# A change to a kernel

A Trainium2 kernel in raw Bass. Each change is traced through the code before it is run; then its result is given, and at the end why.

## The inputs

From the reference program:

~~~python
D_MODEL = 2048
BATCH = 1
SEQ = 128
DEPTH = 1
DEC_BATCH = 1
DEC_SEQ = 512
PAST_LEN = 128
GRID_W = 64
RW_HEADS = 16
RW_HEAD = 64
RW_DIM = RW_HEADS * RW_HEAD
DECAY_LORA = 64
AAA_LORA = 64
GATE_LORA = 128
RW_LN_EPS = 64e-5
HG_HEADS = 8
HG_DK = 128
HG_DV = 128
HG_KDIM = HG_HEADS * HG_DK
HG_VDIM = HG_HEADS * HG_DV
HG_CHUNK = 32
N_EXPERTS = 16
EXPERT_FF = 1024
CAPACITY_FACTOR = 2
NORM_EPS = 1e-6
N_MOD = 6
RW_COLS = 3 * RW_DIM + 2 * DECAY_LORA + 2 * AAA_LORA + GATE_LORA
HG_COLS = 3 * HG_KDIM + 2 * HG_VDIM
GATE_COLS = 2 * D_MODEL
IN_COLS = RW_COLS + HG_COLS + GATE_COLS
kernel_name = 'hybrid_rwkv7_hgrn2_ecmoe_diffusion_step'
_drawn_inputs = setup_inputs
def setup_inputs(seed: int = 0) -> dict:
    key = jax.random.key(seed)
    ks = iter(jax.random.split(key, 32))
    nrm = lambda shape, scale: jax.random.normal(next(ks), shape, jnp.float32) * scale
    uni = lambda shape, lo, hi: jax.random.uniform(next(ks), shape, jnp.float32, lo, hi)
    D = D_MODEL
    return {
        'x_prompt': nrm((BATCH, SEQ, D), 1.0),
        'x_sample': nrm((DEC_BATCH, DEC_SEQ, D), 1.0),
        'c': nrm((DEC_BATCH, D), 1.0),
        'state_rwkv': nrm((DEC_BATCH, DEPTH, 2, RW_HEADS, RW_HEAD, RW_HEAD), 0.5),
        'state_hgrn': nrm((DEC_BATCH, DEPTH, 2, HG_HEADS, HG_DK, HG_DV), 0.5),
        'c_ctx': nrm((D,), 1.0),
        'norm1_g': 1.0 + nrm((DEPTH, D), 0.02),
        'norm2_g': 1.0 + nrm((DEPTH, D), 0.02),
        'final_norm_g': 1.0 + nrm((D,), 0.02),
        'ada_w': nrm((DEPTH, D, N_MOD * D), D ** -0.5),
        'ada_b': nrm((DEPTH, N_MOD * D), 0.02),
        'w_in': nrm((DEPTH, D, IN_COLS), D ** -0.5),
        'rw_mu': uni((DEPTH, 2, RW_COLS), 0.0, 0.5),
        'rw_w0': uni((DEPTH, 2, RW_DIM), -5.0, 1.0),
        'rw_w2': nrm((DEPTH, 2, DECAY_LORA, RW_DIM), 0.5 * DECAY_LORA ** -0.5),
        'rw_a0': nrm((DEPTH, 2, RW_DIM), 0.5),
        'rw_a2': nrm((DEPTH, 2, AAA_LORA, RW_DIM), 0.5 * AAA_LORA ** -0.5),
        'rw_g2': nrm((DEPTH, GATE_LORA, RW_DIM), GATE_LORA ** -0.5),
        'rw_k_k': 0.85 + nrm((DEPTH, RW_DIM), 0.05),
        'rw_k_a': 1.0 + nrm((DEPTH, RW_DIM), 0.05),
        'rw_r_k': nrm((DEPTH, RW_HEADS, RW_HEAD), 0.1),
        'rw_ln_w': 1.0 + nrm((DEPTH, RW_DIM), 0.05),
        'rw_ln_b': nrm((DEPTH, RW_DIM), 0.02),
        'hg_lb': nrm((DEPTH + 1, 2, HG_KDIM), 1.0),
        'hg_norm_g': 1.0 + nrm((DEPTH, HG_VDIM), 0.02),
        'w_br_rwkv': nrm((DEPTH, RW_DIM, D), RW_DIM ** -0.5),
        'w_br_hgrn': nrm((DEPTH, HG_VDIM, D), HG_VDIM ** -0.5),
        'w_out': nrm((DEPTH, D, D), D ** -0.5),
        'moe_router': nrm((DEPTH, D, N_EXPERTS), D ** -0.5),
        'moe_w_gate': nrm((DEPTH, N_EXPERTS, D, EXPERT_FF), D ** -0.5),
        'moe_w_up': nrm((DEPTH, N_EXPERTS, D, EXPERT_FF), D ** -0.5),
        'moe_w_down': nrm((DEPTH, N_EXPERTS, EXPERT_FF, D), EXPERT_FF ** -0.5),
    }
def setup_inputs(seed=0):
    import zlib
    import numpy as np
    out = dict(_drawn_inputs(seed))
    spreads = {}
    factors = {'state_rwkv': 16.63,
     'state_hgrn': 8.0,
     'norm1_g': 2.673,
     'norm2_g': 3.02,
     'final_norm_g': 8.193,
     'rw_ln_w': 3.312,
     'rw_ln_b': 17.669,
     'hg_norm_g': 5.307}
    for name, (base, spread) in spreads.items():
        noise = np.random.default_rng([zlib.crc32(name.encode()), seed]).standard_normal(out[name].shape)
        drawn = base * np.exp(spread * noise) if base else spread * noise
        out[name] = jnp.asarray(drawn.astype(out[name].dtype))
    for name, factor in factors.items():
        out[name] = (out[name] * factor).astype(out[name].dtype)
    return out
~~~

## The kernel

This version passes the check below. Parts that the changes do not touch are left out, as marked.

~~~python
from contextlib import ExitStack, contextmanager
import math
import concourse.bass as bass
from concourse import mybir
P = 128
D = 2048
KT = D // P
NS, NP = 512, 128
T = NS + NP
TT = T // P
GRID_W = 64
RW_HEADS, RW_DIM = 16, 1024
PAIRS = RW_HEADS // 2
L = 64
NCH = T // L
BL = L // 2
HG_HEADS = 8
# ... lines 18 to 31 left out
AX_X = mybir.AxisListType.X
# ... lines 33 to 37 left out
    before = nc.snapshot_sems()
# ... lines 39 to 46 left out
def stage_modulation(nc, I, S):
    with ExitStack() as ctx:
# ... lines 49 to 58 left out
        part = [sb(f"part{i}", [P, 512]) for i in range(2)]
        cond, pick = S["cond"], S["pick"]
        ps = ctx.enter_context(nc.psum_tensor("psA", [P, 8, 512], F32))
# ... lines 62 to 108 left out
        def _(pool):
            C = S["consts"]
# ... lines 111 to 133 left out
        def _(pe):
# ... lines 135 to 154 left out
            def fold(n):
# ... lines 156 to 158 left out
                for c in range(4):
                    at = 8 * (n % 2) + 2 * c
                    mm = nc.tensor.matmul(ps[:, 3, at:at + 2], part[n % 2][:, c * P:(c + 1) * P], pick[:, :], start=True, stop=True)
# ... lines 162 to 178 left out
        def _(act):
            act.wait_ge(s_ptab, 3)
            nc.scalar.activation(th[:, :], S["ptab"][:, 0, C_S:C_S + 2 * KT], ACT.Tanh, scale=0.5).then_inc(s_th, 1)
            def copy(n):
# ... lines 183 to 185 left out
                nc.scalar.activation(part[n % 2][:, :], ps[:, n % BANKS, :], ACT.Copy).then_inc(s_part, 1)
# ... lines 187 to 194 left out
            nc.scalar.activation(std[:, :], ssq[:, :], ACT.Sqrt, scale=1.0 / D, bias=S["consts"]["eps"][:, 0:1]).then_inc(s_std, 1)
# ... lines 196 to 198 left out
        def _(dve):
# ... lines 200 to 218 left out
            for i in range(4):
                js = slice(4 * i, 4 * i + 4)
                dve.wait_ge(s_mod, 2 * i + 2)
                for m in range(2):
                    c = KT * m + 4 * i
                    ins = nc.vector.tensor_tensor(modT[:, c:c + 4, :], ps[:, 3, 8 * m:8 * m + 8].rearrange("p (n s) -> p n s", s=2),
# ... lines 225 to 246 left out
def make_masks(nc, pool, s_m, C):
# ... lines 248 to 271 left out
    link(nc.gpsimd.memset(C["ci"][:, :], 0.0))
    for h in range(2):
        link(nc.gpsimd.affine_select(out=C["ci"][L * h:L * h + L, :], in_=C["ci"][L * h:L * h + L, :],
# ... lines 275 to 295 left out
def stage_lora(nc, I, S):
    with ExitStack() as ctx:
# ... lines 298 to 302 left out
        ps = ctx.enter_context(nc.psum_tensor("psL", [P, 8, 512], F32))
# ... lines 304 to 325 left out
        def _(act):
            for i in range(3):
                act.wait_ge(s_p, i + 1)
                nc.scalar.activation(as_halves(raw[:, i, :]), half_view(ps, 2 * i), ACT.Copy).then_inc(s_raw, 1)
            act.wait_ge(s_mix, 1)
            nc.scalar.activation(lora[:, 0, :], lora[:, 0, :], ACT.Tanh).then_inc(s_th, 1)
            nc.scalar.activation(lora[:, 2, :], lora[:, 2, :], ACT.Tanh, scale=0.5).then_inc(s_th, 1)
# ... lines 333 to 349 left out
def stage_rwkv(nc, I, O, S):
    with ExitStack() as ctx:
        sb = lambda name, shape, dt=F32: ctx.enter_context(nc.sbuf_tensor(name, shape, dt))
        C = S["consts"]
        sems = {}
        def sem(name):
            if name not in sems:
                sems[name] = nc.alloc_semaphore("rw_" + name)
            return sems[name]
# ... lines 359 to 362 left out
        t1, t2, t3, t4, t5 = (sb(f"t{i}", [P, T]) for i in range(1, 6))
        lor = sb("lorasum", [P, 2, 2, T])
        gate = [sb(f"gate{i}", [P, T]) for i in range(2)]
        t6, t7, t8 = (raw[:, i, :] for i in range(3))
        pp, dp, tot = sb("pp", [P, 15]), sb("dp", [P, 9]), sb("tot", [P, NCH])
        both = range(2)
        KR, BK = ([sb(f"{n}{d}", [P, NCH, 2, L]) for d in both] for n in ("KR", "BK"))
        Bc, Kc, Ak, Rb, Rk = ([sb(f"{n}{d}", [P, NCH, L]) for d in both] for n in ("Bc", "Kc", "Ak", "Rb", "Rk"))
        X = [sb(f"X{d}", [P, NCH, 3, L]) for d in both]
        etot = [sb(f"etot{d}", [P, NCH]) for d in both]
        Sc = [sb(f"Sc{d}", [P, 2, L]) for d in both]
        Ec, nR, cSA = ([sb(f"{n}{d}", [P, L]) for d in both] for n in ("Ec", "nR", "cSA"))
        Vn = sb("Vn", [P, NCH, L])
        s0 = sout = sb("s0", [P, 2, L])
        ps = ctx.enter_context(nc.psum_tensor("psR", [P, 8, 512], F32))
        block = ctx.enter_context(nc.Block())
        g2, lora, ci = [S["lw"][:, i] for i in range(2)], S["lora"], C["ci"]
        blockones = C["bd"][:, 0].rearrange("p g l -> p (g l)")
        def cols(b, n, width, at=0):
            return ps[:, b, at:at + n * width].rearrange("p (c l) -> p c l", l=width)
        order = [[c if c < 8 else c for c in range(NCH)], [7 - j for j in range(8)] + [9, 8]]
        HALVES = ((0, 5), (5, 5))
        UNITS, LEV = len(HALVES), 5
        quarter = [slice(BL * i, BL * i + BL) for i in range(4)]
        column = [slice(BL * (i % 2), BL * (i % 2) + BL) for i in range(4)]
        near = [[2 * h + d for h in range(2)] for d in both]
        far = near[::-1]
        flat = lambda d, c: X[d][:, c].rearrange("p m l -> p (m l)")
        YT = X[0][:, :, 1, :].rearrange("p c (g l) -> p c g l", g=2)
        INV = 2 * UNITS * (LEV - 1)
        def tile_source(n):
            if n < 3:
                return n * RW_DIM
            r, i = divmod(n - 3, 7)
            return GATE0 + (4 * r + i) * P if i < 4 else (i - 4) * RW_DIM + (r + 1) * P
        TILES = 3 + 7 * PAIRS - 3
        TILE = 2 * KT
        first_gate = lambda r: 3 + 7 * r
        inv_copied = lambda r, q: r * INV + q + 1
        inv_added = lambda r, q: r * INV + q + 1 - 2 * UNITS
        @block.sync
        def _(sp):
            win = I["w_in"][0].rearrange("(k p) n -> p k n", p=P)
            for n in range(3, TILES):
                sp.wait_ge(sem("tile_done"), n - SLOTS + 1)
                c = tile_source(n)
                sp.dma_start(w[n % SLOTS][:, :, :], win[:, :, c:c + P]).then_inc(S["rw_in"][n % SLOTS], 16)
                if n >= 8 and (n - 8) % 7 == 0 and (n - 8) // 7 + 1 < PAIRS:
                    r = (n - 8) // 7 + 1
                    if r >= 2:
                        sp.wait_ge(sem("gate_sums"), r - 1)
                        sp.wait_ge(sem("lora_sums"), 2 * r - 2)
                    lora_weights(sp, I, S, r)
            for i in (2, 0, 1):
                n = TILES + (i - TILES) % SLOTS
                sp.wait_ge(sem("tile_done"), n - SLOTS + 1)
                c = HG0 + i * HG_DIM
                sp.dma_start(w[i][:, :, :], win[:, :, c:c + P]).then_inc(S["hg_in"][i], 16)
        @block.gpsimd
        def _(pool):
            for r in range(PAIRS):
                if r:
                    pool.wait_ge(sem("final_out"), 32 * r)
                for d in both:
                    pool.dma_start(s0[:, d, :], I["state_rwkv"][0, 0, d].rearrange("h v k -> (h v) k")[r * P:(r + 1) * P, :])\
                        .then_inc(sem("s0_in"), 16)
                def store_gate(i):
                    pool.wait_ge(sem("tile_taken"), first_gate(r) + i + 1)
                    pool.dma_start(S["gates"][4 * r + i], gate[i % 2][:, :]).then_inc(sem(f"gate_out{i % 2}"), 16)
                for i in range(2):
                    store_gate(i)
                for d in both:
                    for g, (c0, n) in enumerate(GROUPS):
                        pool.wait_ge(sem("m_ready"), (2 * r + d) * 3 + g + 1)
                        for q, at in zip(quarter, column):
                            nc.gpsimd.tensor_tensor(X[d][q, c0:c0 + n, 2, 0:BL], X[d][q, c0:c0 + n, 1, at], bcast(ci[q, at], n, 1), ALU.add)\
# ... lines 439 to 442 left out
                for d in both:
                    for i, (q, at) in enumerate(zip(quarter, column)):
                        nc.gpsimd.tensor_copy(X[d][q, :, 0, at], X[d][q, :, 2, 0:BL]).then_inc(sem("tt_placed"), 1)
                    for i in far[d]:
                        nc.gpsimd.memset(X[d][quarter[i], :, 0, BL * d:BL * d + BL], 0.0).then_inc(sem("tt_placed"), 1)
# ... lines 448 to 458 left out
        def _(pe):
            W = lambda name, n: pe.wait_ge(sem(name), n)
            done = [0]
            def fill(count):
                for p in range(done[0], min(done[0] + count, TILES * TILE)):
                    n, i = divmod(p, TILE)
                    h, k = divmod(i, KT)
                    if i == 0:
                        pe.wait_ge(S["rw_in"][n % SLOTS], 16 * (n // SLOTS + 1))
                        if n >= 2:
                            W("tile_taken", n - 1)
# ... lines 470 to 478 left out
            def heads(out, lhsT, rhs, start=True, stop=True, part=False):
                for h in range(2):
                    q = slice(L * h, L * h + L)
                    mm = nc.tensor.matmul(out[q], lhsT[q], rhs[q], start=start, stop=stop, skip_group_check=part)
                return mm
            def grams(r, d):
                for g, (c0, n) in enumerate(GROUPS):
# ... lines 486 to 488 left out
                    for c in range(c0, c0 + n):
                        mm = heads(cols(4, n, P)[:, c - c0, :], Bc[d][:, c, :], KR[d][:, c].rearrange("p g l -> p (g l)"))
# ... lines 491 to 493 left out
                    for c in range(c0, c0 + n):
                        mm = heads(cols(5, n, P)[:, c - c0, :], Kc[d][:, c, :], KR[d][:, c].rearrange("p g l -> p (g l)"))
# ... lines 496 to 498 left out
                    for c in range(c0, c0 + n):
                        mm = heads(cols(6, n, L)[:, c - c0, :], KR[d][:, c, 0, :], Bc[d][:, c, :])
# ... lines 501 to 503 left out
                    for c in range(c0, c0 + n):
                        heads(cols(7, n, P)[:, c - c0, 0:L], Bc[d][:, c, :], ci)
                        mm = heads(cols(7, n, P)[:, c - c0, L:P], Kc[d][:, c, :], ci)
# ... lines 507 to 511 left out
            def inverse(r):
# ... lines 513 to 518 left out
                for i in range(LEV):
                    for d in both:
                        for k, (c0, n) in enumerate(HALVES):
# ... lines 522 to 526 left out
                            for c in range(c0, c0 + n):
                                o = cols(4 + q % 4, n, 3 * BL)[:, c - c0, :]
                                if i == 0:
                                    N = lambda j: X[d][quarter[j], c, 0, column[j]]
                                    M = lambda j: X[d][quarter[j], c, 1, column[j]]
                                    blocks(o[:, 0:BL], M, N)
                                    mm = blocks(o[:, BL:L], N, M)
                                    continue
                                N = lambda j: X[d][quarter[j], c, 1, 0:BL]
                                M = lambda j: X[d][quarter[j], c, 1, BL:L]
                                if i < LEV - 1:
                                    blocks(o[:, 0:BL], M, N)
                                if i < LEV - 2:
                                    mm = blocks(o[:, BL:3 * BL], N, lambda j: flat(d, c)[quarter[j], 3 * BL:5 * BL])
                                else:
                                    mm = blocks(o[:, L:3 * BL], N, lambda j: X[d][quarter[j], c, 2, 0:BL])
                            mm.then_inc(sem("inv_sums"), 1)
                            fill(4)
                fill(5)
                W("inv_copied", INV * (r + 1))
                W("inv_added", INV * (r + 1))
                for k, (c0, n) in enumerate(HALVES):
                    y, t = cols(4 + 2 * k, n, BL), cols(5 + 2 * k, n, BL)
                    for c in range(c0, c0 + n):
                        for d in both:
                            for i, j in zip(near[d], far[d]):
                                nc.tensor.matmul(y[quarter[i], c - c0, :], X[d][quarter[j], c, 0, BL * d:BL * d + BL],
                                                 X[d][quarter[j], c, 2, 0:BL], start=True, stop=True)
                        for d in both:
                            for i in near[d]:
                                mm = nc.tensor.matmul(t[quarter[i], c - c0, :], X[d][quarter[i], c, 2, 0:BL], ci[quarter[i], column[i]],
                                                      start=True, stop=True)
                    mm.then_inc(sem("far_sums"), 1)
                fill(5)
                W("far_taken", UNITS * (r + 1))
                for c in range(NCH):
                    mm = blocks(cols(6, NCH, BL)[:, c, :], lambda j: YT[quarter[j], c, 1, :], lambda j: YT[quarter[j], c, 0, :])
                mm.then_inc(sem("corner"), 1)
            def scan(r):
                W("tt_placed", 12 * (r + 1))
                W("corner_placed", 4 * (r + 1))
                W("s0_in", 32 * (r + 1))
                St = [ps[:, 4 + d, 0:L] for d in both]
                Rs = [ps[:, 4 + d, L:2 * L] for d in both]
                Sa = [ps[:, 4 + d, 2 * L:3 * L] for d in both]
                Yv = lambda c: ps[:, 6, c * L:(c + 1) * L] if c < 8 else ps[:, 7, (c - 8) * L:(c - 7) * L]
                for d in both:
                    heads(St[d], s0[:, d, :], ci).then_inc(sem("s0_turned"), 1)
                for j in range(NCH):
                    q = j % 2
                    hs = j != 8
                    begun = j in (0, 8)
# ... lines 579 to 597 stand in the diff
                        heads(St[d], BK[d][:, c, 0, :], cSA[d], start=False, part=True).then_inc(sem(f"state_sums{d}"), 1)
                        heads(Yv(c), cSA[d], Rb[d][:, c, :], start=False, part=True).then_inc(sem("y_sums"), 1)
                for d in both:
                    W(f"state_ready{d}", 11 * r + 11)
                    heads(St[d], Sc[d][:, 0, :], ci).then_inc(sem("final_turned"), 1)
            fill(3 * TILE)
            for r in range(PAIRS):
                pe.wait_ge(S["lw_in"][r % 2], 80 * (r // 2 + 1))
                if r:
                    W("round_done", r)
                    W("ln_root", r)
                for step in both:
                    if step:
                        W("lora_taken", 4 * r + 2)
                    for h in range(2):
                        for m in range(2):
                            q = slice(L * (m ^ step), L * (m ^ step) + L)
                            mm = nc.tensor.matmul(ps[:, 4 + 2 * m + h, 0:HALF], g2[r % 2][q, m, :], lora[q, m, h * HALF:(h + 1) * HALF],
                                                  start=True, stop=True)
                    mm.then_inc(sem("lora_sums"), 1)
                    fill(8)
                W("lora_taken", 4 * r + 4)
                W("kk_squares", r + 1)
                sums(blockones, t3[:, :], 4).then_inc(sem("kk_sums"), 1)
                W("mixed", 3 * r + 3)
                for c in range(NCH):
                    mm = heads(ps[:, 6 + c // 8, (c % 8) * L:(c % 8 + 1) * L], mix[:, 2, c * L:(c + 1) * L], ci)
                mm.then_inc(sem("v_turned"), 1)
                fill(76)
                W("v_taken", r + 1)
                W("kk_max", r + 1)
                for d in both:
                    for k in range(1, 5):
                        W("factors", 8 * r + 4 * d + k) if k == 4 else None
                    grams(r, d)
                inverse(r)
                fill(4)
                scan(r)
                fill(10)
                W("final_taken", 2 * r + 2)
                W("bonus_products", r + 1)
                sums(blockones, t1[:, :], 4).then_inc(sem("bonus_sums"), 1)
                W("y_taken", 2 * r + 2)
# ... lines 641 to 647 left out
                fill(first_gate(r + 1) * TILE - done[0])
        @block.scalar
        def _(act):
            W = lambda name, n: act.wait_ge(sem(name), n)
            A = nc.scalar.activation
            def take_raw(n, i, r):
# ... lines 654 to 656 left out
                A(as_halves(raw[:, i, :]), half_view(ps, 2 * (n % 2)), ACT.Copy).then_inc(sem("tile_taken"), 1)
            def take_gate(r, i):
                n, k = first_gate(r) + i, 2 * r + i // 2
# ... lines 660 to 662 left out
                A(as_halves(gate[i % 2][:, :]), half_view(ps, 2 * (n % 2)), ACT.Tanh, scale=0.5).then_inc(sem("tile_taken"), 1)
            for i in range(3):
                take_raw(i, i, 0)
            for r in range(PAIRS):
                last = r == PAIRS - 1
                W("derived", r + 1)
                for step in both:
                    W("lora_sums", 2 * r + step + 1)
                    for m in range(2):
                        d = m ^ step
                        A(as_halves(lor[:, d, m, :]), half_view(ps, 4 + 2 * m), ACT.Tanh, scale=0.5, bias=dp[:, 3 + 2 * m + d:4 + 2 * m + d])\
                            .then_inc(sem("lora_taken"), 1)
                W("kk_raw", r + 1)
                A(t3[:, :], kk[:, :], ACT.Square).then_inc(sem("kk_squares"), 1)
                W("v_turned", r + 1)
                A(Vn[:, :, :].rearrange("p c l -> p (c l)"), ps[:, 6:8, :].rearrange("p a n -> p (a n)")[:, 0:T], ACT.Copy).then_inc(sem("v_taken"), 1)
                W("kk_max", r + 1)
                A(t4[:, :], t4[:, :], ACT.Sqrt).then_inc(sem("kk_root"), 1)
                for d in both:
                    W("logs", 2 * r + d + 1)
                    A(etot[d][:, :], tot[:, :], ACT.Exp).then_inc(sem("exps"), 1)
                    A(t6, t5[:, :], ACT.Exp).then_inc(sem("exps"), 1)
                    A(t7, t4[:, :], ACT.Exp).then_inc(sem("exps"), 1)
                    A(t8, t4[:, :], ACT.Exp, scale=-1.0).then_inc(sem("exps"), 1)
                    take_gate(r, d)
                for d in both:
                    for g, (c0, n) in enumerate(GROUPS):
                        W("bk_turned", (2 * r + d) * 3 + g + 1)
                        A(BK[d][:, c0:c0 + n].rearrange("p c g l -> p (c g l)"), ps[:, 7, 0:n * P], ACT.Copy).then_inc(sem("bk_taken"), 1)
                for i in range(LEV - 1):
                    for d in both:
                        for k, (c0, n) in enumerate(HALVES):
                            q = (i * 2 + d) * UNITS + k
                            w = L if i < LEV - 2 else BL
                            if q == 2:
                                take_gate(r, 2)
                            if q == 11:
                                take_gate(r, 3)
                            W("inv_sums", 2 * UNITS * LEV * r + q + 1)
                            A(X[d][:, c0:c0 + n, 1, 0:w], cols(4 + q % 4, n, 3 * BL)[:, :, 0:w], ACT.Copy).then_inc(sem("inv_copied"), 1)
                if not last:
                    take_raw(first_gate(r) + 4, 0, r + 1)
                for k, (c0, n) in enumerate(HALVES):
                    W("far_sums", UNITS * r + k + 1)
                    A(YT[:, c0:c0 + n], ps[:, 4 + 2 * k:6 + 2 * k, 0:n * BL].rearrange("p g (c l) -> p c g l", c=n), ACT.Copy)\
                        .then_inc(sem("far_taken"), 1)
                for j in range(NCH):
                    for d in both:
                        W(f"r_sums{d}", 10 * r + j + 1)
                        A(nR[d][:, :], ps[:, 4 + d, L:2 * L], ACT.Copy, scale=-1.0).then_inc(sem(f"nr_ready{d}"), 1)
                W("y_sums", 20 * r + 20)
                A(ysum[:, 0:NS], ps[:, 6, :], ACT.Copy).then_inc(sem("y_taken"), 1)
                A(ysum[:, NS:T], ps[:, 7, 0:NP], ACT.Copy).then_inc(sem("y_taken"), 1)
                if not last:
                    take_raw(first_gate(r) + 5, 1, r + 1)
                W("y_centred", r + 1)
                A(t2[:, :], t4[:, :], ACT.Square).then_inc(sem("y_squares"), 1)
                W("var_sums", r + 1)
                A(as_halves(t5[:, :]), half_view(ps, 6), ACT.Sqrt, scale=1.0 / L, bias=C["eps"][:, 1:2]).then_inc(sem("ln_root"), 1)
                if not last:
                    take_raw(first_gate(r) + 6, 2, r + 1)
        @block.vector
        def _(dve):
            W = lambda name, n: dve.wait_ge(sem(name), n)
            V = nc.vector
            line = [0]
            def link(ins):
                line[0] += 1
                ins.then_inc(sem("vector_line"), 1)
                W("vector_line", line[0])
            def did(ins, name, n):
                ins.then_inc(sem(name), 1)
                W(name, n)
            for r in range(PAIRS):
                link(V.tensor_copy(pp[:, :], S["ptab"][:, 1, 0:120].rearrange("p (n e) -> p n e", e=PAIRS)[:, :, r]))
                link(V.tensor_tensor(dp[:, 0:3], pp[:, 0:3], pp[:, 3:6], ALU.add))
                link(V.tensor_scalar(dp[:, 0:3], dp[:, 0:3], -1.0, 1.0, ALU.mult, ALU.add))
                link(V.tensor_scalar(dp[:, 3:7], pp[:, 9:13], 0.5, None, ALU.mult))
                link(V.tensor_scalar(dp[:, 7:8], pp[:, 7:8], 0.5, None, ALU.mult))
                did(V.tensor_scalar(dp[:, 8:9], pp[:, 7:8], -0.5, 1.0, ALU.mult, ALU.add), "derived", r + 1)
                for i in range(3):
                    W("tile_taken", i + 1 if r == 0 else first_gate(r) - 3 + i + 1)
                    mix_neighbours(nc, link, mix[:, i, :], raw[:, i, :], dp[:, i:i + 1], pp[:, i:i + 1], pp[:, 3 + i:4 + i])
                    dve.sem_inc(sem("mixed"), 1)
                rT, kT, vT = mix[:, 0, :], mix[:, 1, :], mix[:, 2, :]
                did(V.tensor_scalar(kk[:, :], kT, pp[:, 6:7], None, ALU.mult), "kk_raw", r + 1)
                W("kk_sums", r + 1)
                did(V.tensor_scalar(as_halves(t4[:, :]), half_view(ps, 4), 1e-24, None, ALU.max), "kk_max", r + 1)
                W("kk_root", r + 1)
                link(V.reciprocal(t4[:, :], t4[:, :]))
                link(V.tensor_tensor(kk[:, :], kk[:, :], t4[:, :], ALU.mult))
                for d in both:
# ... lines 755 to 770 left out
                    if d == 0:
                        did(V.tensor_tensor(t5[:, :], t4[:, :], l1, ALU.subtract), "logs", 2 * r + 1)
                    else:
                        link(V.tensor_tensor(chunks(t5[:, :]), bcast(tot[:, :], L, 2), chunks(t4[:, :]), ALU.subtract))
                        did(V.tensor_tensor(t4[:, :], t5[:, :], l1, ALU.add), "logs", 2 * r + 2)
                    W("exps", 8 * r + 4 * d + 4)
                    V.tensor_tensor(KR[d][:, :, 0, :], chunks(kk[:, :]), chunks(t6), ALU.mult).then_inc(sem("factors"), 1)
                    V.tensor_tensor(KR[d][:, :, 1, :], chunks(rT), chunks(t7), ALU.mult).then_inc(sem("factors"), 1)
                    V.tensor_tensor(Bc[d][:, :, :], chunks(l2), chunks(t8), ALU.mult).then_inc(sem("factors"), 1)
                    did(V.tensor_tensor(Kc[d][:, :, :], chunks(t3[:, :]), chunks(t8), ALU.mult), "factors", 8 * r + 4 * d + 4)
                dve.sem_inc(sem("raw_free"), 1)
                for d in both:
                    mNT, mI, mN, mA = (0, 1, 2, 4) if d == 0 else (2, 3, 0, 5)
                    for g, (c0, n) in enumerate(GROUPS):
                        u = (2 * r + d) * 3 + g
                        cs = slice(c0, c0 + n)
                        G1, G2, G3 = cols(4, n, P), cols(5, n, P), cols(6, n, L)
                        mask = lambda m: bcast(C["cm"][:, m], n, 1)
                        W("g1", u + 1)
                        V.tensor_tensor(X[d][:, cs, 1, :], G1[:, :, 0:L], mask(mNT), ALU.mult).then_inc(sem("m_ready"), 1)
                        W("m_ready", u + 1)
                        dve.sem_inc(sem("g1_taken"), 1)
                        V.tensor_tensor(Rb[d][:, cs, :], G1[:, :, L:P], mask(mI), ALU.mult).then_inc(sem("g1_taken"), 1)
                        W("g2", u + 1)
                        V.tensor_tensor(Ak[d][:, cs, :], G2[:, :, 0:L], mask(mA), ALU.mult).then_inc(sem("g2_taken"), 1)
                        V.tensor_tensor(Rk[d][:, cs, :], G2[:, :, L:P], mask(mI), ALU.mult).then_inc(sem("g2_taken"), 1)
                        W("g3", u + 1)
                        V.tensor_tensor(X[d][:, cs, 0, :], G3, mask(mN), ALU.mult).then_inc(sem("g3_taken"), 1)
                for i in range(1, LEV):
                    for d in both:
                        for k, (c0, n) in enumerate(HALVES):
                            q = (i * 2 + d) * UNITS + k
                            W("inv_sums", 2 * UNITS * LEV * r + q + 1)
                            if i < LEV - 1:
                                W("inv_copied", inv_copied(r, q))
                            if i > 1:
                                W("inv_added", inv_added(r, q - 2 * UNITS))
                            V.tensor_tensor(X[d][:, c0:c0 + n, 2, 0:BL], X[d][:, c0:c0 + n, 2, 0:BL], cols(4 + q % 4, n, 3 * BL)[:, :, L:3 * BL],
                                            ALU.add).then_inc(sem("inv_added"), 1)
                W("corner", r + 1)
                for d in both:
                    for i in near[d]:
                        V.tensor_copy(X[d][quarter[i], :, 0, BL * (1 - d):BL * (1 - d) + BL], cols(6, NCH, BL)[quarter[i]])\
                            .then_inc(sem("corner_placed"), 1)
                for d in both:
                    W("s0_turned", 2 * r + d + 1)
                    did(V.tensor_copy(Sc[d][:, 0, :], ps[:, 4 + d, 0:L]), f"state_ready{d}", 11 * r + 1)
                for d in both:
                    c = order[d][0]
                    link(V.tensor_scalar(Ec[d][:, :], Sc[d][:, 0, :], etot[d][:, c:c + 1], None, ALU.mult))
                for j in range(NCH):
                    q = (j + 1) % 2
                    for d in both:
                        W(f"sa_sums{d}", 10 * r + j + 1)
                        V.tensor_copy(cSA[d][:, :], ps[:, 4 + d, 2 * L:3 * L]).then_inc(sem(f"sa_ready{d}"), 1)
                    for d in both:
                        c = order[d][j]
                        W(f"state_sums{d}", 10 * r + j + 1)
                        if j == 8:
                            V.tensor_scalar(Sc[d][:, q, :], ps[:, 4 + d, 0:L], etot[d][:, c:c + 1], None, ALU.mult)\
                                .then_inc(sem(f"state_ready{d}"), 1)
                        else:
                            V.scalar_tensor_tensor(out=Sc[d][:, q, :], in0=ps[:, 4 + d, 0:L], scalar=etot[d][:, c:c + 1], in1=Ec[d][:, :],
                                                   op0=ALU.mult, op1=ALU.add).then_inc(sem(f"state_ready{d}"), 1)
                    if j != 9 and j != 7:
                        for d in both:
                            c = order[d][j + 1]
                            W(f"state_ready{d}", 11 * r + j + 2)
                            link(V.tensor_scalar(Ec[d][:, :], Sc[d][:, q, :], etot[d][:, c:c + 1], None, ALU.mult))
                link(V.tensor_tensor(t1[:, :], kds[:, :], rT, ALU.mult))
                did(V.tensor_scalar(t1[:, :], t1[:, :], pp[:, 8:9], None, ALU.mult), "bonus_products", r + 1)
                for d in both:
                    W("final_turned", 2 * r + d + 1)
                    if r:
                        W("final_out", 32 * r)
                    V.tensor_copy(sout[:, d, :], ps[:, 4 + d, 0:L]).then_inc(sem("final_ready"), 1)
                    W("final_ready", 2 * r + d + 1)
                    dve.sem_inc(sem("final_taken"), 1)
                W("bonus_sums", r + 1)
                V.tensor_tensor(as_halves(t3[:, :]), half_view(ps, 4), as_halves(vT), ALU.mult).then_inc(sem("bonus_ready"), 1)
                W("mean_sums", r + 1)
                did(V.scalar_tensor_tensor(out=as_halves(t4[:, :]), in0=half_view(ps, 6), scalar=-1.0 / L,
                                           in1=as_halves(ysum[:, :]), op0=ALU.mult, op1=ALU.add), "y_centred", r + 1)
                W("ln_root", r + 1)
                link(V.reciprocal(t5[:, :], t5[:, :]))
                link(V.tensor_tensor(t4[:, :], t4[:, :], t5[:, :], ALU.mult))
                link(V.tensor_scalar(t4[:, :], t4[:, :], pp[:, 13:14], pp[:, 14:15], ALU.mult, ALU.add))
                W("bonus_ready", r + 1)
                link(V.tensor_tensor(t4[:, :], t4[:, :], t3[:, :], ALU.add))
                W("gate_sums", r + 1)
                if r:
                    W("outr_out", 16 * r)
                did(V.tensor_tensor(as_halves(outr[:, :]), as_halves(t4[:, :]), half_view(ps, 4), ALU.mult), "round_done", r + 1)
HLEV = (1, 2, 4, 8, 16, 32, 64)
HKINDS = 5
def stage_hgrn(nc, I, O, S):
    with ExitStack() as ctx:
        sb = lambda name, shape, dt=F32: ctx.enter_context(nc.sbuf_tensor(name, shape, dt))
        C = S["consts"]
        sems = {}
        def sem(name):
            if name not in sems:
                sems[name] = nc.alloc_semaphore("hg_" + name)
            return sems[name]
# ... lines 875 to 879 left out
        both = range(2)
# ... lines 881 to 892 left out
        ps = ctx.enter_context(nc.psum_tensor("psH", [P, 8, 512], F32))
# ... lines 894 to 896 left out
        TILES = HG_HEADS * HKINDS
# ... lines 898 to 904 left out
        def _(sp):
            win = I["w_in"][0].rearrange("(k p) n -> p k n", p=P)
            s0 = lambda d: I["state_hgrn"][0, 0, d].rearrange("h k v -> (h k) v")
# ... lines 908 to 919 left out
            for r in range(HG_HEADS):
# ... lines 921 to 923 left out
                for d, c in ((0, 0), (1, TT - 2)):
                    sp.dma_start(st[d][:, c, :], s0(d)[r * P:(r + 1) * P, :]).then_inc(sem("s0_in"), 16)
# ... lines 926 to 933 left out
                if r == HG_HEADS - 2:
                    sp.wait_ge(sem("projected"), TILES)
# ... lines 936 to 958 left out
        def _(pe):
# ... lines 960 to 962 left out
            def fill(count):
                for p in range(done[0], min(done[0] + count, TILES * TILE)):
# ... lines 965 to 978 left out
            for r in range(HG_HEADS):
# ... lines 980 to 1026 left out
                fill(min((r + 2) * HKINDS * TILE, TILES * TILE) - done[0])
        @block.scalar
        def _(act):
# ... lines 1030 to 1032 left out
            A(lbp[:, 0, :], lbp[:, 0, :], ACT.Tanh, scale=0.5).then_inc(sem("lb_tanh"), 1)
            def take_raw(r, kinds):
                for i in kinds:
# ... lines 1036 to 1042 left out
                    if tan is not None:
                        t = A(as_halves(th[:, tan, :]), src, ACT.Tanh, scale=0.5)
                    if raw is not None:
                        t = A(as_halves(halfraw[:, raw[0], :]), src, ACT.Copy, scale=raw[1])
                    t.then_inc(sem("raw_taken"), 1)
            take_raw(0, range(HKINDS))
            for r in range(HG_HEADS):
                last = r == HG_HEADS - 1
                W("v_turned", r + 1)
                A(vn[:, :, :].rearrange("p a b -> p (a b)"), wide(4), ACT.Copy).then_inc(sem("vn_ready"), 1)
                if not last:
                    take_raw(r + 1, range(3))
                for d in both:
                    W("k_turned", 2 * r + d + 1)
                    A(kn[d][:, :, :].rearrange("p a b -> p (a b)"), wide(4 + 2 * d), ACT.Copy).then_inc(sem("kn_ready"), 1)
# ... lines 1058 to 1062 left out
                A(as_halves(rt[:, :]), half_view(ps, 6), ACT.Sqrt, scale=1.0 / P, bias=C["eps"][:, 0:1]).then_inc(sem("norm_root"), 1)
# ... lines 1064 to 1066 left out
        def _(dve):
# ... lines 1068 to 1076 left out
            def did(ins, name, n):
                ins.then_inc(sem(name), 1)
                W(name, n)
# ... lines 1080 to 1086 left out
            for r in range(HG_HEADS):
# ... lines 1088 to 1096 left out
                did(V.tensor_tensor(qs[1][:, :], key[0][:, :], key[1][:, :], ALU.add), "diag_ready", r + 1)
# ... lines 1098 to 1103 left out
                def scale(l):
# ... lines 1105 to 1122 left out
                def take(g):
                    W("grams", grams(r, g))
                    did(V.copy_predicated(att[:, :, :], i32(bcast(hm[:, g, :], TT, 1)), wide(gram_bank(g)).rearrange("p (c t) -> p c t", t=P)),
                        "att_taken", grams(r, g))
                scale(0)
# ... lines 1128 to 1130 left out
                for l in range(NL):
                    if l + 1 < NL:
                        scale(l + 1)
# ... lines 1134 to 1143 left out
                for d in both:
                    W("kv_sums", 2 * r + d + 1)
                    did(V.tensor_copy(fin[:, d, :], tok(4 + 2 * d, TT - 1)), "fin_ready", 2 * r + d + 1)
# ... lines 1147 to 1157 left out
                did(V.tensor_tensor(o1[:, :], wide(4), rt[:, :], ALU.mult), "o_scaled", r + 1)
                did(V.scalar_tensor_tensor(out=S["br"][:, 1, r, :], in0=o1[:, :], scalar=S["ptab"][:, 2, HGN + r:HGN + r + 1], in1=sgate[:, :],
# ... lines 1160 to 1164 left out
def stage_merge(nc, I, S):
    with ExitStack() as ctx:
# ... lines 1167 to 1172 left out
        part = [sb(f"mpart{i}", [P, 512]) for i in range(2)]
# ... lines 1174 to 1180 left out
        ps = ctx.enter_context(nc.psum_tensor("psM", [P, 8, 512], F32))
# ... lines 1182 to 1213 left out
        def _(pe):
            def fold(j, s=0):
# ... lines 1216 to 1218 left out
                if j in GATES:
                    mm = nc.tensor.matmul(ps[:, 7, :], S["pickb"][:, s, :], part[j % 2][:, :], start=True, stop=True)
                else:
                    for c in range(4):
                        mm = nc.tensor.matmul(ps[:, 7, 2 * c:2 * c + 2], part[j % 2][:, c * P:(c + 1) * P], pick[:, :], start=True, stop=True)
# ... lines 1224 to 1250 left out
        def _(act):
            for j in range(KT):
# ... lines 1253 to 1255 left out
                nc.scalar.activation(part[j % 2][:, :], ps[:, 6, :], ACT.Copy).then_inc(s_part, 1)
# ... lines 1257 to 1295 left out
def stage_out_norm(nc, I, S):
    with ExitStack() as ctx:
# ... lines 1298 to 1304 left out
        wr, part = sb("wr", [P, KT, 32]), sb("rpart", [P, P])
# ... lines 1306 to 1308 left out
        ps = ctx.enter_context(nc.psum_tensor("psO", [P, 8, 512], F32))
# ... lines 1310 to 1320 left out
        bank = lambda n, t: (5 * n + t) % 8 if n < LAST else (7, 0)[t % 2]
        uses = [(n, t) for n in range(NG) for t in range(TT)]
        order = {u: i for i, u in enumerate(uses)}
        taken = lambda n, t: max([i for i, u in enumerate(uses[:order[n, t]]) if bank(*u) == bank(n, t)], default=-1)
# ... lines 1325 to 1359 left out
        def _(pe):
# ... lines 1361 to 1388 left out
            def logits(t):
                pe.wait_ge(s_rc, t + 1)
                nc.tensor.matmul(ps[:, 6, t * NE:(t + 1) * NE], part[:, :], S["pick16"][:, :], start=True, stop=True).then_inc(s_lg, 1)
# ... lines 1392 to 1427 left out
        def _(act):
            A = nc.scalar.activation
            def squares(n, t):
                u = order[n, t]
# ... lines 1432 to 1435 left out
            def halves(t):
                s = 0 if t < TT - 1 else 1
                act.wait_ge(s_ht, t + 1)
                for k in range(8):
                    A(h2T[:, k, t * P:(t + 1) * P], ps[:, 1 + k // 4, (k % 4) * P:(k % 4 + 1) * P], ACT.Identity,
                      scale=A2[:, k, s:s + 1], bias=modT[:, 3 * KT + k, s:s + 1]).then_inc(s_h2a, 1)
            def copy(t):
# ... lines 1443 to 1445 left out
                A(part[:, :], ps[:, 5, 0:P], ACT.Copy).then_inc(s_rc, 1)
# ... lines 1447 to 1449 left out
            for t in range(TT):
                squares(LAST, t)
                act.wait_ge(s_v, t + 1)
                A(root[:, t:t + 1], var[:, t:t + 1], ACT.Sqrt, scale=1.0 / D, bias=S["consts"]["eps"][:, 0:1]).then_inc(s_root, 1)
# ... lines 1454 to 1463 left out
        def _(dve):
            V = nc.vector
            def products(n, t):
                u, s = order[n, t], 0 if t < TT - 1 else 1
# ... lines 1468 to 1476 left out
            def norm(t):
                dve.wait_ge(s_q, order[LAST, t] + 1)
# ... lines 1479 to 1524 left out
def expert_order():
    gate_up = lambda e: [("gu", e, k, g) for k in range(KT // KC) for g in range(2)]
    down = lambda e: [("dn", e, m, 0) for m in range(FF // P)]
    order = gate_up(0)
    for e in range(1, NE):
        order = order + gate_up(e) + down(e - 1)
    return order + down(NE - 1)
# ... lines 1532 to 1546 left out
def stage_experts(nc, I, S):
    with ExitStack() as ctx:
# ... lines 1549 to 1557 left out
        order = expert_order()
        place = {c: n for n, c in enumerate(order)}
# ... lines 1560 to 1573 left out
        ps = ctx.enter_context(nc.psum_tensor("psE", [P, 8, 512], F32))
# ... lines 1575 to 1584 left out
        def _(sp):
            for n in range(EARLY, len(order)):
# ... lines 1587 to 1629 left out
        def _(pe):
            ident = S["consts"]["ident"]
            T = nc.tensor.transpose
# ... lines 1633 to 1733 left out
        def _(act):
            A = nc.scalar.activation
            for e in range(NE):
                act.wait_ge(s_gus, e + 1)
                A(hid[:, :], ps[:, 0, :], ACT.Tanh, scale=0.5).then_inc(s_tanh, 1)
                A(hidp[:, :], ps[:, 2, 0:256], ACT.Tanh, scale=0.5).then_inc(s_tanh, 1)
# ... lines 1740 to 1742 left out
                A(hidTp[:, :, :, :].rearrange("p m c s -> p (m c s)"), ps[:, 7, 0:256], ACT.Copy).then_inc(s_hidT, 1)
                act.wait_ge(s_ht, 2 * e + 2)
                A(hidT[:, :, :, :].rearrange("p m c s -> p (m c s)"), ps[:, 6, :], ACT.Copy).then_inc(s_hidT, 1)
# ... lines 1746 to 1825 left out
def stage_final(nc, I, O, S):
    with ExitStack() as ctx:
# ... lines 1828 to 1847 left out
        def _(act):
            A = nc.scalar.activation
            for t in range(TT):
# ... lines 1851 to 1855 left out
                A(root[:, t:t + 1], ssq[:, t:t + 1], ACT.Sqrt, scale=1.0 / D, bias=S["consts"]["eps"][:, 0:1]).then_inc(s_root, 1)
# ... lines 1857 to 1867 left out
def build_layer(nc, I, O):
    with ExitStack() as ctx:
        sb = lambda name, shape, dt=F32: ctx.enter_context(nc.sbuf_tensor(name, shape, dt))
        S = {"consts": {"ident": sb("ident", [P, P]), "bd": sb("bdmask", [P, 1, 2, L]), "cm": sb("cmask", [P, 6, L]),
                        "ci": sb("cident", [P, L]), "ns": sb("nstart", [P, T]), "ones": sb("ones", [P, P]), "eps": sb("epsv", [P, 2])},
# ... lines 1873 to 1885 left out
        with nc.sbuf_tensor("hT", [P, KT, T], F32) as hT, nc.sbuf_tensor("slot0", [P, KT, P], F32) as w0,\
                nc.sbuf_tensor("slot1", [P, KT, P], F32) as w1, nc.sbuf_tensor("slot2", [P, KT, P], F32) as w2:
            S["hT"], S["slots"] = hT, [w0, w1, w2]
            with nc.sbuf_tensor("lora", [P, 3, T], F32) as lora, nc.sbuf_tensor("lw", [P, 2, 3, P], F32) as lw:
# ... lines 1890 to 1913 left out
def kernel(**inputs):
# ... lines 1915 to 1918 left out
    arrays, I, O = {}, {}, {}
    for name in _INS:
        a = _np.ascontiguousarray(inputs[name])
        arrays[f"in_{name}"] = a
        I[name] = nc.dram_tensor(f"in_{name}", a.shape, F32, kind="ExternalInput").ap()
# ... lines 1924 to 1928 left out
~~~

## The check

Each version is built for the chip and then run in the instruction-level simulator with its race detector on. The run must end, and the outputs must be finite and agree with the reference within bounds. A version can fail by a data race, a semaphore race, a deadlock, NaN or inf, wrong values, a read of memory that it has not written, or a refusal by the build. The simulator fills memory that was never written with NaN and refuses most reads of bytes that still belong to an earlier tile.

## Change 1, to the kernel above

~~~diff
--- before.py
+++ after.py
@@ -579,19 +579,18 @@
                     for d in both:
                         c = order[d][j]
                         W(f"state_ready{d}", 11 * r + j + 1)
-                        heads(Rs[d], Ak[d][:, c, :], Vn[:, c, :], stop=not hs, part=True)
-                        mm = heads(St[d], BK[d][:, c, 1, :], Vn[:, c, :], start=False, stop=False, part=True)
+                        mm = heads(Rs[d], Ak[d][:, c, :], Vn[:, c, :], stop=not hs, part=True)
                         if hs:
                             mm = heads(Rs[d], KR[d][:, c, 0, :], Sc[d][:, q, :], start=False, part=True)
                         mm.then_inc(sem(f"r_sums{d}"), 1)
+                        heads(St[d], BK[d][:, c, 1, :], Vn[:, c, :], start=False, stop=False, part=True)
                     for d in both:
+                        W(f"nr_ready{d}", 10 * r + j + 1)
+                        heads(Sa[d], X[d][:, order[d][j], 0, :], nR[d], start=False, part=True).then_inc(sem(f"sa_sums{d}"), 1)
                         c = order[d][j]
                         heads(Yv(c), Vn[:, c, :], Rk[d][:, c, :], start=begun and d == 0, stop=False, part=True)
                         if hs:
                             heads(Yv(c), Sc[d][:, q, :], KR[d][:, c, 1, :], start=False, stop=False, part=True)
-                    for d in both:
-                        W(f"nr_ready{d}", 10 * r + j + 1)
-                        heads(Sa[d], X[d][:, order[d][j], 0, :], nR[d], start=False, part=True).then_inc(sem(f"sa_sums{d}"), 1)
                     for d in both:
                         c = order[d][j]
                         W(f"sa_ready{d}", 10 * r + j + 1)
~~~

### Trace

1. The hunk makes three edits in `scan`.
 - In the first `d` loop, `mm` now names the `Rs[d]` matmul. `heads(St[d], BK[d][:, c, 1, :], ...)` moves below `mm.then_inc(sem(f"r_sums{d}"), 1)`. Both outputs lie in bank 4+d: `St` in columns 0:64, `Rs` in 64:128.
 - The `nr_ready` wait and the `Sa[d]` matmul (bank 4+d, columns 128:192) move to the top of the second `d` loop, ahead of the `Yv` matmuls (bank 6 or 7).
 - The separate `Sa` loop is removed. No semaphore name, count, tile or shape is new.

2. Do the counts hold?
 - `r_sums{d}` still rises once per trip. At j=0, r=0 it reaches 1, and ACT waits for `10 * r + j + 1` = 1. At j=8, `hs` is False and `mm` is the `Ak` matmul with `stop=True`, giving 9. At j=9 it reaches 10.
 - `nr_ready` and `sa_sums` also rise once per trip and direction.
 - Without the new `mm =`, j=8 would have had no fresh handle; that line supplies it. Counts close.

3. Could the earlier `Sa` wait deadlock?
 - At j=0 the PE issues both directions' `r_sums` increments in the first loop, then waits `nr_ready0` >= 1.
 - ACT needs only `r_sums0`, writes `nR[0]`, then takes `r_sums1`.
 - DVE waits `sa_sums0`, then `sa_sums1`. The PE issues `Sa[1]` after `Yv` of direction 0, which waits for nothing from DVE.
 - The second loop ends before `W(f"sa_ready{d}", ...)`. No cycle.

4. Are the accumulation bits still right in bank 4+d?
 - The `Ak` matmul has the default `start=True`, so it clears the bank's bits in both halves' quadrants and writes columns 64:128.
 - With `hs`, the `KR` matmul adds there. `St` with `start=False` finds clear bits and overwrites, and `Sa` does likewise. The later `BK[...,0,:]` matmul adds onto `St`.
 - Each column sees the same sequence of operands as before. No value changes by this route.

5. Are the `Y` groups intact?
 - At j=0, chunks 0 and 7 are both in bank 6, and direction 0 opens it with `start=True`. At j=4, chunks 4 and 3 add into columns that already have bits set. At j=8, chunks 8 and 9 are in bank 7, again opened by direction 0.
 - `cSA` contributions still follow both `Vn` terms. `Sa` in bank 4 or 5 does not clear bank 6 or 7. Closed.

6. Is `nR[d]` safe to overwrite? ACT writes it for j+1 after `r_sums{d}` = j+2, an increment from a matmul issued after `Sa` of trip j. The Trainium skill's TensorE page states that matmuls complete in program order, so that wait covers the read.

7. What touches bank 4+d while ACT reads it?
 - ACT runs `W(f"r_sums{d}", 10 * r + j + 1)` and then `A(nR[d][:, :], ps[:, 4 + d, L:2 * L], ACT.Copy, scale=-1.0)`. This reads bank 4 for d=0, on all 128 partitions.
 - Previously the increment sat on the last `Rs` matmul after `St` (or on `St` itself at j=8), so in-order completion put `St` before the read. The next PE write into that bank was `Sa`, behind `W(f"nr_ready{d}", ...)`. In between, the PE wrote only the other direction's bank and bank 6 or 7.
 - Now the increment fires with `Rs`, and the very next PE instructions are the two `St[d]` matmuls into columns 0:64 of the same bank, in the same quadrants.
 - No wait stands between them. `nr_ready{d}` comes only later, in the second loop.

8. Do disjoint columns save it? The skill's PSUM page says a TensorE write and a ScalarE read of one bank and quadrant at the same time collide, whichever columns they use; that page wants bank × quadrant guarded. ACT's read of columns 64:128 and the `St` write of 0:64 share bank 4 and all four quadrants.

9. Is the overlap met on every trip? For r=0, j=0, d=0: `r_sums0` becomes 1, ACT may be idle at its wait, and the PE continues with `St[0]`. The same holds for d=1 in bank 5, for j=4 and for j=8. Nothing orders the pair in either direction.

10. The other bank 4+d accesses remain guarded: DVE's `cSA` copy by `sa_sums` and `sa_ready`, and DVE's `Sc` read by `state_sums` and the next `state_ready`. The moved `Sa` still follows `nr_ready`.

11. Counts, accumulation and progress hold, so values or a hang are not the expected failure. The one fault is the unordered `St[d]` write against ACT's `Rs[d]` read in banks 4 and 5, present from the first scan trip. The forecast is a PSUM bank conflict reported as a data race; the doubt is only whether byte-disjoint columns are flagged.

Verdict before the run: it fails with a data race (chance of passing: 12 in 100).

### Result

The version failed with a data race.

~~~text
PsumBankConflict: PSUM bank conflict (core 0): Activation READ(psR) and the earlier PE WRITE(psR) both use PSUM bank 4, partitions 0-31, and nothing orders them: the earlier instruction is PE instruction #1700 and engine Activation is only synchronized with PE instructions through #1699.
Prior Instruction I-2951 :  PE Matmult out=[dt.float32@psR_set+2048:[[4096, 64], [1, 64]]] in=[dt.float32@Vn_set:[[640, 64], [1, 64]], dt.float32@BK0_set+64:[[1280, 64], [1, 64]]] start_tensor_calc=False stop_tensor_calc=False tile_size=(64, 64) tile_position=(0, 0) 
Current Instruction I-15815 : ACT Activation wait:S[rw_r_sums0]>=1 out=[dt.float32@nR0_set:[[64, 128], [1, 64]]] in=[dt.float32@psR_set+2112:[[4096, 128], [1, 64]], 0, -1, 0] func=ActivationFunctionType.Copy  update:S[rw_nr_ready0]++1
~~~

## Trying a fix

Step 7 found it. The message's PE #1700 is the first `St[0]` matmul, at `psR_set+2048` (bank 4, column 0); ACT's read starts at 2112, column 64, after `rw_r_sums0` >= 1, which covers PE only through #1699. `St[d]` must fall between the `nr_ready{d}` wait and `sa_sums{d}`.

~~~diff
--- before.py
+++ after.py
@@ -584,7 +584,8 @@
                             mm = heads(Rs[d], KR[d][:, c, 0, :], Sc[d][:, q, :], start=False, part=True)
                         mm.then_inc(sem(f"r_sums{d}"), 1)
-                        heads(St[d], BK[d][:, c, 1, :], Vn[:, c, :], start=False, stop=False, part=True)
                     for d in both:
                         W(f"nr_ready{d}", 10 * r + j + 1)
+                        c = order[d][j]
+                        heads(St[d], BK[d][:, c, 1, :], Vn[:, c, :], start=False, stop=False, part=True)
                         heads(Sa[d], X[d][:, order[d][j], 0, :], nR[d], start=False, part=True).then_inc(sem(f"sa_sums{d}"), 1)
                         c = order[d][j]
~~~

`nr_ready{d}` is raised by the `nR` copy itself, so `St[d]` now follows ACT's read. It stays ahead of the `Sa[d]` matmul that raises `sa_sums{d}`, so DVE's `cSA` copy cannot meet it either. `c` is set afresh, since the first loop leaves direction 1's chunk in it. `Ak` still clears the bits before `St` writes, and no count changes. The remaining risk is a fault in a left-out line that the first one hid. Chance of passing: 94 in 100.

The patched version passed the check.

The run confirms that `St[d]` behind the `nr_ready{d}` wait clears the conflict in the simulator; the patched version was not run on a chip. It cures the fault. "`St[d]` must fall between" is too strong: behind the `sa_ready{d}` wait, ahead of the `BK[d][:, c, 0, :]` matmul, DVE's `cSA` copy is also over. The patch keeps the early `r_sums{d}` but gives up `St` overlapping ACT's copy, and puts `St` ahead of `Sa`.

## Why change 1 failed

PSUM is guarded by bank × quadrant, not by address, so an increment that wakes a reader also leaves the bank open to whatever the PE issues next without a wait. In the kernel before the change, the `St` matmul preceded the increment, or carried it at j=8, and matmuls complete in program order.

A chip would be exposed too. The PSUM page of the Trainium skill reports, as measured, that a TensorE write overlapping a ScalarE read in one bank and quadrant raises `PSUM_COLLISION`, and that the colliding reader mostly gets wrong data. This kernel was not run on a chip.

The trace in hindsight. The forecast was right. Steps 7 and 8 decided it, and step 9's first case, r=0, j=0, d=0, is the one that the message names. The result settles the doubt left in step 11: byte-disjoint columns are flagged. The j=4, j=8 and d=1 cases follow from the same code but were not reported, since the check stopped at the first. The patched version moves `St[d]` for every trip and both directions, and it passed. The deciding lines are all printed.

To carry over. When a change moves a semaphore increment earlier past a matmul, check whether that matmul writes a PSUM bank and quadrant that the woken engine reads or writes, even in other columns, with no other wait that orders the two.
